# A change to a kernel

A Trainium2 kernel in raw Bass. Each change is traced through the code before it is run; then its result is given, and at the end why.

## The inputs

From the reference program:

~~~python
D_MODEL = 1024
BATCH = 1
SEQ = 256
DEPTH = 2
GRID_W = 64
CTX_LEN = 256
EPS = 1e-6
NEG_INF = -1e30
D_A = 1024
K_A = 3
N_HEADS = 8
N_KV = 2
HEAD_DIM = 128
GROUP = N_HEADS // N_KV
Q_W = N_HEADS * HEAD_DIM
KV_W = N_KV * HEAD_DIM
WINDOW = 128
BLOCK = 128
ROPE_THETA = 10000.0
D_C = 1024
K_C = 4
LRU_BLOCKS = 8
LRU_BS = D_C // LRU_BLOCKS
LRU_C = 8.0
D_D = 1024
K_D = 31
N_BRANCH = 4
D_FF = -(-8 * D_MODEL // (3 * 256)) * 256
SPLIT_SIZES = (D_A, D_A, D_A, Q_W, KV_W, KV_W, D_C, D_C, D_D, D_D, N_BRANCH * D_MODEL)
N_IN = 3 * D_A + Q_W + 2 * KV_W + 2 * D_C + 2 * D_D + N_BRANCH * D_MODEL
kernel_name = 'hybrid_parallel_dit_block'
_drawn_inputs = setup_inputs
def setup_inputs(seed: int = 0) -> dict:
    key = jax.random.key(seed)
    ks = iter(jax.random.split(key, 40))
    f32 = jnp.float32
    def nrm(shape, scale):
        return jax.random.normal(next(ks), shape, f32) * scale
    u = jax.random.uniform(next(ks), (DEPTH, 2, D_C), f32, 0.9, 0.999)
    s = u ** (1.0 / LRU_C)
    lam = jnp.log(s) - jnp.log1p(-s)
    return {
        'x': nrm((BATCH, SEQ, D_MODEL), 1.0),
        'c': nrm((BATCH, D_MODEL), 1.0),
        'ctx': nrm((BATCH, CTX_LEN, D_MODEL), 1.0),
        'c_ctx': nrm((D_MODEL,), 1.0),
        'w_mod': nrm((DEPTH, D_MODEL, 6 * D_MODEL), 0.5 * D_MODEL ** -0.5),
        'b_mod': nrm((DEPTH, 6 * D_MODEL), 0.02),
        'g_mix': 1.0 + nrm((DEPTH, D_MODEL), 0.02),
        'w_in': nrm((DEPTH, D_MODEL, N_IN), D_MODEL ** -0.5),
        'conv_a': nrm((DEPTH, K_A, D_A), K_A ** -0.5),
        'sink': nrm((DEPTH, N_HEADS), 0.5),
        'conv_c': nrm((DEPTH, K_C, D_C), K_C ** -0.5),
        'conv_c_b': nrm((DEPTH, D_C), 0.02),
        'lru_wa': nrm((DEPTH, 2, LRU_BLOCKS, LRU_BS, LRU_BS), LRU_BS ** -0.5),
        'lru_ba': nrm((DEPTH, 2, D_C), 0.02),
        'lru_wx': nrm((DEPTH, 2, LRU_BLOCKS, LRU_BS, LRU_BS), LRU_BS ** -0.5),
        'lru_bx': nrm((DEPTH, 2, D_C), 0.02),
        'lru_lam': lam,
        'conv_d': nrm((DEPTH, K_D, D_D), K_D ** -0.5),
        'conv_d_b': nrm((DEPTH, D_D), 0.02),
        'ln_d_g': 1.0 + nrm((DEPTH, D_D), 0.02),
        'ln_d_b': nrm((DEPTH, D_D), 0.02),
        'w_a_out': nrm((DEPTH, D_A, D_MODEL), D_A ** -0.5),
        'w_b_out': nrm((DEPTH, Q_W, D_MODEL), Q_W ** -0.5),
        'w_c_out': nrm((DEPTH, D_C, D_MODEL), D_C ** -0.5),
        'w_d_out': nrm((DEPTH, D_D, D_MODEL), D_D ** -0.5),
        'w_out': nrm((DEPTH, D_MODEL, D_MODEL), D_MODEL ** -0.5),
        'g_ffn': 1.0 + nrm((DEPTH, D_MODEL), 0.02),
        'w_ffn_in': nrm((DEPTH, D_MODEL, 2 * D_FF), D_MODEL ** -0.5),
        'w_ffn_out': nrm((DEPTH, D_FF, D_MODEL), D_FF ** -0.5),
        'g_final': 1.0 + nrm((D_MODEL,), 0.02),
    }
def setup_inputs(seed=0):
    import zlib
    import numpy as np
    out = dict(_drawn_inputs(seed))
    spreads = {}
    factors = {'g_mix': 3.714,
     'sink': 8.0,
     'lru_ba': 48.656,
     'lru_bx': 37.798,
     'conv_d_b': 38.489,
     'ln_d_g': 64.0,
     'ln_d_b': 64.0,
     'g_ffn': 7.502,
     'g_final': 8.419,
     'conv_c_b': 3.563}
    for name, (base, spread) in spreads.items():
        noise = np.random.default_rng([zlib.crc32(name.encode()), seed]).standard_normal(out[name].shape)
        drawn = base * np.exp(spread * noise) if base else spread * noise
        out[name] = jnp.asarray(drawn.astype(out[name].dtype))
    for name, factor in factors.items():
        out[name] = (out[name] * factor).astype(out[name].dtype)
    return out
~~~

## The kernel

This version passes the check below. Parts that the changes do not touch are left out, as marked.

~~~python
from contextlib import ExitStack
import numpy as np
import concourse.bass as bass
from concourse import mybir
P = 128
F32 = mybir.dt.float32
F32R = mybir.dt.float32r
ALU = mybir.AluOpType
ACT = mybir.ActivationFunctionType
AX = mybir.AxisListType
ds = bass.ds
DEPTH = 2
D = 1024
KC = D // P
NX = 256
NC = 256
NT = NX + NC
# ... lines 18 to 28 left out
HALF = SLAB // 2
# ... lines 30 to 103 left out
    def __init__(self, sem, names, base=0):
        self.sem = sem
# ... lines 106 to 109 left out
def build(nc, stream, modw, lruw, xT, cT, prm, rope, consts, outT):
    with ExitStack() as ctx:
# ... lines 112 to 141 left out
        LT = sb("LT", 5 * 16)
# ... lines 143 to 165 left out
        QL = [TMPR[:, (2 + s) * NT:(3 + s) * NT] for s in range(2)]
        MROW = [tmp(6, 0, NX), tmp(6, NX, NT)]
        ALT = [CD[:, 0:NT], tmp(2), CD[:, NT:2 * NT], tmp(3), tmp(5), tmp(6), PADA[:, 0:NT], PADA[:, NT:2 * NT]]
        KR = [CD[:, 4 * NT:5 * NT], CD[:, 5 * NT:6 * NT]]
        QR = [[S[:, (6 + t) * NT + s * NX:(6 + t) * NT + s * NX + NX] for t in range(2)] for s in range(2)]
        def lru(n, j, w=NT):
# ... lines 172 to 177 stand in the diff
            return PRM[:, ds(i + (l * NPRM + _cols[name]), n)] if not isinstance(i, int) else \
                PRM[:, l * NPRM + _cols[name] + i:l * NPRM + _cols[name] + i + n]
        def row(t, j, w=NT, a=0):
            return t[:, j * NT + a:j * NT + a + w] if isinstance(j, int) else t[:, ds(j * NT + a, w)]
        def urow(t, k, c, w=NX, a=0):
            at = k * UROW + c * (NX + 2) + a
# ... lines 184 to 190 left out
        def scratch(nm, k, c, c_all):
            if nm == "n1":
# ... lines 193 to 196 left out
        def normed(nm):
            return (HH, HL) if nm == "n1" else (ZH, ZL)
# ... lines 199 to 202 left out
        def bank(b, w=NT, a=0):
            return PS[:, b, a:a + w]
# ... lines 205 to 232 left out
        def stage_sems(l):
            a = {}
            def st(name, names=""):
                a[name] = Steps(sem(f"{name}_{l}"), names)
# ... lines 237 to 240 left out
            st("lam_a", "abs exp")
            st("lam_v", "pos den inv z z2 p6 p5 p4 p3 p2 p1 p0 log sp c0 c1 hb")
            first = " ".join(f"m0_{p} m1_{p} a0_{p} a1_{p}" for p in range(KC // 2)) if l == 0 else "m0 m1 a0 a1"
            st("mod_v", f"b2 {first} m2 m3 m4 m5 a2 a3 m6 m7" if l == 0 else f"b2 {first} a2")
            for nm in ("n1", "n2"):
                for eng in "apvhsg":
                    st(f"{nm}_{eng}")
# ... lines 248 to 255 left out
            both("ci_a", "r0 r1 i0 i1 t0 t1 a0 a1", KC)
            both("ci_s", "s0 s1", KC)
            both("ci_v", "iu0 iu1 w0 w1", KC)
            both("ci_r", "b0 b1 h0 h1 rec y", KC)
            st("ci_h", "zh")
            st("ci_l", "zl")
            st("ci_p", "gates")
            st("ac_a", "c" if l else "c zh")
            st("ac_v", "c0 c1 c2" if l else "c0 c1 c2 zl")
            st("cd")
# ... lines 266 to 268 left out
            st("ab_v", "p0 l0 l1" if l else "e0 e1 p0 p1 l0")
            for nm in ("co", "ao", "do"):
                both(f"{nm}_a", "sg", KC)
            st("bo_a", "sg")
            both("ao_v", "t", KC)
            both("do_v", "t", KC)
            st("bo_v", "s")
            again("kv_a", "c0 sw v0 v1 x0 x1 h0 h1")
            again("kv_v", "a0 a1 b0 s0 b1 s1 vl l0 l1")
            st("q_a", "sw x0 x1" if l == 0 else "sw")
            st("q_v", "a0 b0 s0 b1 s1")
            ctx_unit = l == 0
            st("di_qs")
            both("di_ql", "q", KC)
# ... lines 283 to 289 stand in the diff
            again("ln_v", " ".join([f"a{k}" for k in tiles[1:]] + ["mu"] + [f"c{k}" for k in tiles] + [f"v{k}" for k in tiles[1:]]
                                + ["rstd", "n0"]
                                + [f"n{k} s{k - 1}" for k in tiles if k > 0] + [f"s{KC - 1}"]))
            again("ln_a", " ".join([f"q{k}" for k in tiles] + ["rms"] + [f"g{k}" for k in tiles]))
            again("ln_p", "mean var")
            st("ln_h")
            st("ln_l")
            st("pad_v")
            st("ws_a")
            st("ws_v")
            for nm in ("wo", "fo"):
                st(f"{nm}_v", "x0")
# ... lines 302 to 318 left out
        def swap_home(l, n):
            return 6 if l and n == 3 else 6 + n % 2
        def head_query(l, n):
            return bank(swap_home(l, 0), NX) if l and n == 0 else row(CD, n, NX if l else NT)
# ... lines 323 to 391 left out
        def _(pool):
# ... lines 393 to 408 left out
            def norm_low(l, nm, c_all):
                for k in range(KC):
                    if nm == "n2" and l == 0 and k == KC - 1:
# ... lines 412 to 444 left out
        def _(pe):
# ... lines 446 to 650 left out
            for l in range(DEPTH):
                a = L[l]
                W = seqs_of(l) * NX
                if l > 0:
                    pe.wait_ge(a["mod_v"].sem, a["mod_v"].at(0, "m1"))
# ... lines 656 to 734 left out
                for n in range(HEADS):
# ... lines 736 to 747 left out
                    for x, steps in parts + [("", 2 * KC)]:
# ... lines 749 to 756 left out
                        if x == "s2":
                            pe.wait_ge(a["q_v"].sem, a["q_v"].at(2, "s1"))
                            scores(n, 2, kv, s)
                        elif x == "late":
                            if n == 1 and l:
                                pe.wait_ge(a["q_v"].sem, a["q_v"].at(2, "s1"))
                            weigh(n - 1, late, (n - 1) // (HEADS // KVH))
                        elif x:
                            if n == 0 and x == "o01":
                                pe.wait_ge(a["q_v"].sem, a["q_v"].at(3, "s1"))
# ... lines 767 to 792 left out
                stage_and_sums(l, "w_out", KC, lambda k: pe.wait_ge(a["ws_v"].sem, k + 1), l, "n2", W, W)
# ... lines 794 to 813 left out
        def _(act):
            def fn(out, in_, f, **kw):
                return nc.scalar.activation(out, in_, f, **kw)
            def high(m, s, halves=range(2), half=HALF):
                act.wait_ge(raw_loaded[s], 16 * m + 16)
                for h in halves:
                    x = slice(s * SLAB + h * half, s * SLAB + (h + 1) * half)
                    fn(WH[:, x], RAW[:, x], ACT.Copy).then_inc(hi_done[s], 1)
            def tiles(m, s, t=1):
                act.wait_ge(tile_done[s], 2 * m + (t + 1))
# ... lines 824 to 832 left out
            def stage(l, name, body, some=None, rows_first=False, opening=None):
                b, pairs = pair_base(l, name), dict(STAGES)[name] // 2
                last = (l, name) == (DEPTH - 1, STAGES[-1][0])
                def one(i, s, more=True, high_first=True, half=HALF):
                    if more:
                        tiles(i + b, s)
                    if high_first and more:
                        high(i + (b + 1), s, half=half)
                    all_out(act, l, name)
                    body(2 * i + s, s, i + b)
                    if not high_first and more:
                        high(i + (b + 1), s, half=half)
# ... lines 845 to 863 left out
            def stage_and_squares(l, name, after, nm, w):
                b, end = pair_base(l, name), (l, name) == (DEPTH - 1, STAGES[-1][0])
                table(ACT.Sqrt)
                for n in range(4):
                    i, s = n // 2, n % 2
                    if nm == "n2" and n == (2 if l else 3):
                        unscaled_high(l, range(4 if l else KC - 2), True)
                    if n < (2 if end else 3):
                        tiles(i + b, s)
                        high(i + b + 1, s, half=SHORT if name == LAST_OUT and n < 2 else HALF)
                    first = L[l][residual_of(name) + "_v"]
                    if nm == "n2" and n == 3 and l:
# ... lines 876 to 878 left out
                    if nm == "n2" and n == 3:
                        if l:
                            unscaled_high(l, range(KC - 2, KC - 1))
                        tiles(i + b, s)
                        high(i + b + 1, s, range(1))
                    out_of(act, l, name, n)
                    norm_squares(after, nm, w, range(2 * n + 1, 2 * n + 2))
                if nm == "n2":
# ... lines 887 to 903 left out
            def norm_root(l, nm, c_all):
                na, np_ = L[l][nm + "_a"].sem, L[l][nm + "_p"].sem
                act.wait_ge(np_, 1)
                fn(tmp(0, 0, c_all * NX // P), bank(7, c_all * NX // P), ACT.Sqrt, scale=1.0 / D, bias=EPSC).then_inc(na, 1)
# ... lines 908 to 939 left out
            table(ACT.Sqrt)
# ... lines 941 to 946 left out
            fn(tmp(0), bank(7), ACT.Sqrt, scale=1.0 / D, bias=EPSC).then_inc(L[0]["n1_a"].sem, 1)
            high(0, 0)
            for p in range(MOD_FIRST // 2):
                mod_copy(p, p)
                norm_high(0, "n1", 0, 2, range(2 * p, 2 * p + 2))
            for l in range(DEPTH):
# ... lines 953 to 955 left out
                if l > 0:
                    norm_root(l, "n1", 2)
                    high(pair_base(l, "c_in"), 1)
                    norm_high(l, "n1", 0, 2)
                else:
                    high(0, 1)
# ... lines 962 to 965 left out
                def front(n):
                    s, m = n % 2, b + n // 2
                    act.wait_ge(tile_done[s], 2 * m + 1)
                    fn(padded(n, 2), seqs(bank(2 * s), 2), ACT.Copy).then_inc(fa.sem, 1)
                    tiles(m, s)
                    act.wait_ge(slab_out[1 - s], m + (1 + s))
                    fn(tmp(4, 0, W), bank(2 * s + 1, W), ACT.Square).then_inc(fa.sem, 1)
# ... lines 973 to 979 stand in the diff
                    fn(seqs(tmp(4, 0, W), C), padded(n, C), ACT.Tanh, scale=GELU_C * GELU_A).then_inc(fa.sem, 1)
                def decays(n):
                    act.wait_ge(a["ci_p"].sem, n + 1)
                    if n > 1:
                        act.wait_ge(a["ci_l"].sem, n - 1)
                    for j, name in enumerate(("r", "i")):
                        for d in range(2):
                            out = lru(n, 2 * d + j)
                            fn(seqs(out, 2) if d else ctx_first(out), seqs(bank(4 + 2 * d + j), 2), ACT.Tanh, scale=0.5,
                               bias=hb(n + 16 * j + 8 * d)).then_inc(aa.sem, 1)
                    for d in range(2):
                        act.wait_ge(aa.sem, aa.at(n, f"r{d}"))
                        fn(lru(n, 4 + d), lru(n, 2 * d), ACT.Tanh, scale=lc(1, n, d), bias=lc(1, n, d)).then_inc(aa.sem, 1)
                    for d in range(2):
                        fn(lru(n, 6 + d), lru(n, 2 * d), ACT.Exp, scale=lc(0, n, d), bias=lc(0, n, d)).then_inc(aa.sem, 1)
                def z_high(n):
                    act.wait_ge(a["ci_r"].sem, a["ci_r"].at(n, "y"))
                    fn(row(ZH, n, W), lru(n, 5, W), ACT.Copy).then_inc(a["ci_h"].sem, 1)
                for n in range(KC):
# ... lines 999 to 1002 left out
                    high(m + 1, s)
# ... lines 1004 to 1014 left out
                tiles(b, 0)
# ... lines 1016 to 1018 left out
                high(b + 1, 0)
# ... lines 1020 to 1026 left out
                tiles(b, 1)
                for t in range(2):
                    fn(row(SR, 4 + t), bank(2 + t), ACT.Copy).then_inc(ks.sem, 1)
                high(b + 1, 1)
# ... lines 1031 to 1034 left out
                act.wait_ge(a["kv_v"].sem, a["kv_v"].at(0, "s1"))
# ... lines 1036 to 1042 left out
                def q_in(n, s, m):
                    qs = a["q_a"].sem
                    if n == 0:
                        act.wait_ge(a["kv_v"].sem, a["kv_v"].at(0, "s1"))
                    if n > 1:
                        act.wait_ge(a["q_v"].sem, a["q_v"].at(2 if n == 3 and l else n - 2, "s1"))
                    if n == 2 and l:
                        act.wait_ge(a["di_ql"].sem, a["di_ql"].at(0, "q"))
                    swapped(PS[:, 2 * s:2 * s + 2, :], swap_home(l, n)).then_inc(qs, 1)
# ... lines 1052 to 1056 left out
                dv, da, dp = a["di_v"], a["di_a"], a["di_p"]
# ... lines 1058 to 1060 left out
                for n in range(3):
                    tiles(b + n // 2, n % 2)
                    if l:
                        high(b + n // 2 + 1, n % 2, range(1))
                    q_in(n, n % 2, b + n // 2)
                    if n == 1:
                        act.wait_ge(a["q_v"].sem, a["q_v"].at(0, "s1" if l else "s0"))
                        stage_q(0, 0)
                    high(b + n // 2 + 1, n % 2, range(l, 2))
# ... lines 1070 to 1084 left out
                tiles(b + 1, 1)
                high(b + 2, 1)
# ... lines 1087 to 1097 left out
                def d_in(n, s, m, more=True):
                    def turned(u):
                        act.wait_ge(dp.sem, dp.at(n, f"t{u}"))
                        if u == 2:
                            act.wait_ge(dp.sem, dp.at(n, "o01"))
                        if (n, u) == (0, 1):
                            act.wait_ge(a["ci_l"].sem, KC)
                        fn(PTH[u % 2], bank(4 + u), ACT.Copy).then_inc(da.sem, 1)
# ... lines 1106 to 1109 left out
                        stage_q(n + 1, 1 - s)
                    if n > 0:
                        head_out(n - 1)
                    turned(0)
                    if units == 3:
                        probs(n, 2)
# ... lines 1116 to 1128 stand in the diff
                    d_in(n, n % 2, b + n // 2, more=n < KC - 1)
                head_out(KC - 1)
                table(ACT.Sigmoid)
                if l:
                    b = pair_base(l, "c_out")
                    act.wait_ge(a["di_z"].sem, a["di_z"].at(KC - 1, "z"))
                    for n in range(KC):
                        s, m = n % 2, b + n // 2
                        tiles(m, s)
                        high(m + 1, s)
# ... lines 1139 to 1141 left out
                else:
                    stage(l, "c_out", gate("co"), some=(0, 3))
                    b = pair_base(l, "c_out") + 3
                    tiles(b, 0)
                    high(b + 1, 0)
# ... lines 1147 to 1151 left out
                    tiles(b, 1)
                    gate("co")(KC - 1, 1, b)
                    high(b + 1, 1)
# ... lines 1155 to 1180 left out
                fn(tmp(5, 0, W), bank(5, W), ACT.Sqrt, scale=1.0 / D, bias=EPS4).then_inc(la.sem, 1)
                if l:
                    tiles(b, 0)
                    gate("ao")(4, 0, b)
                    high(b + 1, 0, range(1))
                for k in range(KC):
                    act.wait_ge(lv.sem, max(lv.at(0, f"n{k}"), lv.at(0, f"s{k - 2}") if k > 1 else 0))
                    fn(bank(5 + k % 2, W), row(CD, k, W), ACT.Sigmoid, bias=par(l, "ln_b", k)).then_inc(la.sem, 1)
                    if k == KC // 2 and l == 0:
                        tiles(b, 0)
                        high(b + 1, 0)
                    if l and k == 1:
                        high(b + 1, 0, range(1, 2))
                    if l and k == 5:
                        tiles(b, 1)
                        high(b + 1, 1, range(1))
# ... lines 1197 to 1199 left out
                tiles(b, 1)
                high(b + 1, 1, range(l, 2))
                gate("ao")(5, 1, b)
                b = pair_base(l, "a_out") + 3
                tiles(b, 0)
                high(b + 1, 0)
# ... lines 1206 to 1210 left out
                tiles(b, 1)
                gate("ao")(KC - 1, 1, b)
                high(b + 1, 1)
                stage(l, "d_out", gate("do"), some=(0, 3))
                b = pair_base(l, "d_out") + 3
                for s in range(2):
# ... lines 1217 to 1221 left out
                    tiles(b, s)
                    if s:
                        gate("do")(6 + s, s, b)
                        high(b + 1, s)
                    else:
                        high(b + 1, s)
# ... lines 1228 to 1230 left out
                stage_and_squares(l, "w_out", l, "n2", W)
                m = pair_base(l, "ff_in0")
                norm_root(l, "n2", C)
                if l == 0:
                    table(ACT.Sigmoid)
                high(m, 1, range(1, 2))
                def next_high():
                    tiles(m, 0)
                    high(m + 1, 0, range(1))
                turns = (3, 5) if l else (5, 6)
                norm_high(l, "n2", 24, C, between={turns[0]: next_high,
                                                   turns[1]: lambda: high(m + 1, 0, range(1, 2))})
# ... lines 1243 to 1246 left out
                for f in range(len(FF_PARTS)):
# ... lines 1248 to 1252 left out
                    def unscaled_in(m):
                        tiles(m, 0)
                        for c in range(C):
                            ue = a["un_e"]
                            act.wait_ge(ue.sem, ue.at(0, f"r0{c}"))
# ... lines 1258 to 1269 left out
            fn(tmp(0, 0, NX // P), bank(7, NX // P), ACT.Sqrt, scale=1.0 / D, bias=EPSC).then_inc(fin_a, 1)
            diagonals(fin_v, NX // P)
        @block.vector
        def _(dve):
            V = nc.vector
            def tt(out, x, y, op):
                return V.tensor_tensor(out, x, y, op)
            def stt(out, x, sc, y, op0, op1):
                return V.scalar_tensor_tensor(out, x, sc, y, op0, op1)
            def ts(out, x, s1, s2, op0, op1=None):
                return V.tensor_scalar(out, x, s1, s2, op0, op1) if op1 is not None else V.tensor_scalar(out, x, s1, None, op0)
            MUL, ADD, SUB, MAX = ALU.mult, ALU.add, ALU.subtract, ALU.max
# ... lines 1282 to 1319 left out
            def unit_part(w, c):
# ... lines 1321 to 1342 left out
                V.tensor_reduce(ACROSS[:, at:at + 16], flipped.rearrange("p (b x) -> p b x", x=32), AX.X, ADD).then_inc(unit_sum, 1)
# ... lines 1344 to 1350 left out
            def low(m, s, half=HALF):
                dve.wait_ge(hi_done[s], 2 * m + 2)
                x = slice(s * SLAB + half, s * SLAB + 2 * half)
                tt(WL[:, x], RAW[:, x], WH[:, x].bitcast(F32), SUB).then_inc(lo_done[1][s], 1)
            def z_low(n, w, src, at=0, zh=ZH, zl=ZL):
                return tt(row(zl, n, w, at), src, row(zh, n, w, at).bitcast(F32), SUB)
            def decay_rates(l):
                la, lv = L[l]["lam_a"], L[l]["lam_v"]
                k0, y, pos, z, z2 = (LT[:, 0:16], LT[:, 16:32], LT[:, 32:48], LT[:, 48:64], LT[:, 64:80])
                dve.wait_ge(la.sem, 2)
                ts(pos, par(l, "lam", 0, 16), -1.0, 0.0, MUL, MAX).then_inc(lv.sem, 1)
                ts(k0, y, 2.0, None, ADD).then_inc(lv.sem, 1)
                dve.wait_ge(lv.sem, lv.at(0, "den"))
                V.reciprocal(z, k0).then_inc(lv.sem, 1)
                dve.wait_ge(lv.sem, lv.at(0, "inv"))
                tt(z, z, y, MUL).then_inc(lv.sem, 1)
                dve.wait_ge(lv.sem, lv.at(0, "z"))
                tt(z2, z, z, MUL).then_inc(lv.sem, 1)
                dve.wait_ge(lv.sem, lv.at(0, "z2"))
                ts(k0, z2, 1.0 / 15, None, MUL).then_inc(lv.sem, 1)
                for j in range(6, 0, -1):
                    dve.wait_ge(lv.sem, lv.at(0, f"p{j}"))
                    stt(k0, k0, 1.0 / (2 * j + 1), z2, ADD, MUL).then_inc(lv.sem, 1)
                dve.wait_ge(lv.sem, lv.at(0, "p0"))
                stt(k0, k0, 1.0, z, ADD, MUL).then_inc(lv.sem, 1)
                dve.wait_ge(lv.sem, lv.at(0, "log"))
                stt(k0, k0, 2.0, pos, MUL, ADD).then_inc(lv.sem, 1)
                dve.wait_ge(lv.sem, lv.at(0, "sp"))
                for j, f in enumerate((-4.0, 2.0)):
                    ts(LC[:, 16 * j:16 * j + 16], k0, f, None, MUL).then_inc(lv.sem, 1)
                ts(HB, par(l, "ba", 0, 32), 0.5, None, MUL).then_inc(lv.sem, 1)
# ... lines 1382 to 1395 left out
            for l in range(DEPTH):
# ... lines 1397 to 1400 left out
                def modulation(j, lo, n, vectors=2):
                    dve.wait_ge(mod_cols, MOD_FIRST // 2 + j + 1)
                    for c in range(vectors):
                        tt(MOD[:, c * 48 + lo:c * 48 + lo + n[c]], PS[:, 4, c * n[0]:c * n[0] + n[c]],
                           par(l, "b_mod", lo, n[c]), ADD).then_inc(mv.sem, 1)
                def amplitudes(which, g, off, after, last, vectors=2):
                    dve.wait_ge(mv.sem, mv.at(0, after))
                    for c in range(vectors):
                        stt(AMP[:, (2 * which + c) * KC:(2 * which + c + 1) * KC],
                            MOD[:, c * 48 + off:c * 48 + off + KC], 1.0, par(l, g, 0, KC), ADD, MUL).then_inc(mv.sem, 1)
                    dve.wait_ge(mv.sem, mv.at(0, last))
                ts(BD2[:, :], par(l, "conv_d_b", 0, KC), 2.0, None, MUL).then_inc(mv.sem, 1)
# ... lines 1413 to 1417 left out
                if l == 0:
# ... lines 1419 to 1427 left out
                    for p in range(KC // 2):
                        dve.wait_ge(mod_cols, p + 1)
                        for c in range(2):
                            tt(MOD[:, c * 48:c * 48 + 16].rearrange("p (h n) -> p h n", h=2)[:, :, 2 * p:2 * p + 2],
                               PS[:, 4, 0:32].rearrange("p (h n c) -> p c h n", h=2, c=2)[:, c, :, 2 * p:2 * p + 2],
                               par(l, "b_mod", 0, 16).rearrange("p (h n) -> p h n", h=2)[:, :, 2 * p:2 * p + 2], ADD).then_inc(mv.sem, 1)
                        dve.wait_ge(mv.sem, mv.at(0, f"m1_{p}"))
                        for c in range(2):
                            stt(AMP[:, c * KC + 2 * p:c * KC + 2 * p + 2], MOD[:, c * 48 + 8 + 2 * p:c * 48 + 10 + 2 * p], 1.0,
                                par(l, "g_mix", 2 * p, 2), ADD, MUL).then_inc(mv.sem, 1)
# ... lines 1438 to 1441 left out
                        def first_low(k, c):
                            dve.wait_ge(na, KC + 1 + 2 * k + c + 1)
                            stt(row(HL, k, NX, c * NX), row(S, k, NX, c * NX), MOD[:, c * 48 + k:c * 48 + k + 1],
                                row(HH, k, NX, c * NX).bitcast(F32), ADD, SUB).then_inc(nh, 1)
# ... lines 1446 to 1456 left out
                else:
                    modulation(3, 0, (48, 16))
                    amplitudes(0, "g_mix", 8, "m1", "a1")
                    amplitudes(1, "g_ffn", 32, "a1", "a2", vectors=1)
                    dve.wait_ge(pads_cleared, 2)
                def norm(nm, which, shift, c_all):
# ... lines 1463 to 1472 left out
                    def lows(k):
                        for c in [c for c in range(c_all) if not on_gpsimd(k, c, c_all)]:
                            dve.wait_ge(na, KC + 1 + k * c_all + c + 1)
                            stt(row(rest, k, NX, c * NX), scratch(nm, k, c, c_all),
                                MOD[:, c * 48 + shift + k:c * 48 + shift + k + 1],
                                row(rounded, k, NX, c * NX).bitcast(F32), ADD, SUB).then_inc(nh, 1)
# ... lines 1479 to 1483 left out
                if l > 0:
                    inverse_root("n1", 2)
                    norm("n1", 0, 0, 2)
                def conv(out, src_at, n, c, name, taps, step, first_bias=None, some=None):
                    o = seqs(out, c)
                    for k in some or range(taps):
                        src, w = src_at(k - taps // 2), par(l, name, n + 8 * k)
                        if k == 0 and first_bias is not None:
                            ins = ts(o, src, w, first_bias, MUL, ADD)
                        elif k == 0:
                            ins = ts(o, src, w, None, MUL)
                        else:
                            ins = stt(o, src, w, o, MUL, ADD)
                        step(k, ins)
                av, aa = a["ci_v"], a["ci_a"]
                fa, fv = a["cf_a"], a["cf_v"]
                ar = a["ci_r"]
                def lows(n):
                    s, m = n % 2, b + n // 2
                    for h in range(2):
                        dve.wait_ge(hi_done[s], 2 * m + (h + 1))
                        x = slice(s * SLAB + h * HALF, s * SLAB + (h + 1) * HALF)
                        tt(WL[:, x], RAW[:, x], WH[:, x].bitcast(F32), SUB).then_inc(lo_done[h][s], 1)
                def front(n):
# ... lines 1508 to 1512 left out
                    def tap(k, ins):
                        ins.then_inc(fv.sem, 1)
                        if k == 0 and n > 2:
                            z_out(n - 3)
# ... lines 1517 to 1519 left out
                    stt(padded(n, C), seqs(tmp(4, 0, W), C), 1.0 / GELU_A, seqs(bank(2 * s + 1, W), C), ADD, MUL).then_inc(fv.sem, 1)
                def gelu(n):
                    s = n % 2
                    dve.wait_ge(fa.sem, fa.at(n, "th"))
                    stt(padded(n, C), seqs(tmp(4, 0, W), C), 1.0, seqs(bank(2 * s + 1, W), C), ADD, MUL).then_inc(slab_out[s], 1)
                def weights(n):
                    for d in range(2):
                        dve.wait_ge(aa.sem, aa.at(n, f"i{d}"))
                        u, i = tmp(n % 2), lru(n, 2 * d + 1)
                        stt(seqs(i, 2), seqs(i, 2), 1.0, seqs(u, 2) if d else ctx_first(u), ADD, MUL).then_inc(av.sem, 1)
                def sums(n):
                    for d in range(2):
                        dve.wait_ge(aa.sem, aa.at(n, f"a{d}"))
                        dve.wait_ge(av.sem, av.at(n, f"iu{d}"))
                        x = lru(n, 2 * d + 1)
                        stt(x, lru(n, 6 + d), 1.0, x, ADD, MUL).then_inc(av.sem, 1)
                def driven(n, d):
                    return bank(4 + d) if n == KC - 1 else lru(n, 2 * d + 1)
                def drives(n):
# ... lines 1539 to 1545 stand in the diff
                        h, x, c = lru(n, 4 + d), driven(n, d), lru(n, 6 + d)
                        if d:
                            h, x, c = h[:, ::-1], x[:, ::-1], c[:, ::-1]
                        V.tensor_tensor_scan(h, c, x, 0.0, MUL, ADD).then_inc(ar.sem, 1)
                def outputs(n):
                    dve.wait_ge(ar.sem, ar.at(n, "h1"))
                    tt(seqs(lru(n, 0, W), C), ctx_first(lru(n, 4))[:, 0:C], seqs(lru(n, 5, W), C), ADD).then_inc(ar.sem, 1)
                    dve.wait_ge(ar.sem, ar.at(n, "rec"))
                    dve.wait_ge(slab_out[n % 2], b + n // 2 + 2)
                    stt(seqs(lru(n, 5, W), C), seqs(lru(n, 0, W), C), 0.25, padded(n, C), MUL, MUL).then_inc(ar.sem, 1)
                def z_out(n):
                    dve.wait_ge(a["ci_h"].sem, n + 1)
                    z_low(n, W, lru(n, 5, W)).then_inc(a["ci_l"].sem, 1)
# ... lines 1559 to 1572 left out
                z_out(KC - 3)
# ... lines 1574 to 1578 left out
                z_out(KC - 2)
                def gated(which, first=False, at=0):
                    def body(n, s, m):
                        sa = a[which + "_a"]
                        dve.wait_ge(sa.sem, sa.at(n, "sg"))
                        if first:
                            tt(row(S, n, W), tmp(at + s, 0, W), bank(2 * s + 1, W), MUL).then_inc(slab_out[s], 1)
                        else:
                            sv = a[which + "_v"]
                            dve.wait_ge(slab_out[1 - s], m + (1 + s))
                            tt(bank(7, W), tmp(s, 0, W), bank(2 * s + 1, W), MUL).then_inc(sv.sem, 1)
                            dve.wait_ge(sv.sem, sv.at(n, "t"))
                            tt(row(S, n, W), row(S, n, W), bank(7, W), ADD).then_inc(slab_out[s], 1)
                    return body
                def cosines(sa, sv, n, s, out):
                    for t in range(2):
                        dve.wait_ge(sa.sem, sa.at(n, f"x{t}" if "x0" in sa.names else "sw"))
                        tt(out(t), bank(2 * s + t, NX), COS, MUL).then_inc(*((slab_out[s], 1) if t else (sv.sem, 1)))
                def turned(sv, sa, n, home, out, total=None):
                    dve.wait_ge(sa.sem, sa.at(n, "sw"))
                    for t in range(2):
                        turn = bank(home, NX, t * NX)
                        tt(turn, turn, SIN, MUL).then_inc(sv.sem, 1)
                        dve.wait_ge(sv.sem, sv.at(n, f"b{t}"))
                        tt((total or out)(t), out(t), turn, ADD).then_inc(sv.sem, 1)
# ... lines 1604 to 1607 left out
                for t in range(2):
# ... lines 1609 to 1612 left out
                    tt(KT[t][:, 0:NX], KR[t][:, 0:NX], COS, MUL).then_inc(kv.sem, 1)
                turned(kv, ks, 0, 6, lambda t: KT[t][:, 0:NX])
                for t in range(2):
                    dve.wait_ge(ks.sem, ks.at(0, f"v{t}"))
                    tt(row(SR, 6 + t), bank(2 + t), row(SR, 4 + t).bitcast(F32), SUB).then_inc(*((slab_out[1], 1) if t else (kv.sem, 1)))
                for t in range(2):
                    dve.wait_ge(ks.sem, ks.at(0, f"h{t}"))
                    tt(KL[t], KT[t], KH[t].bitcast(F32), SUB).then_inc(kv.sem, 1)
                def query(n, t):
                    return row(CD, 2 * n + t, NX)
                def q_low(n):
                    s = n % 2
                    dve.wait_ge(a["di_qs"].sem, n + 1)
                    tt(QL[s][:, 0:W], head_query(l, n), QH[s][:, 0:W].bitcast(F32), SUB).then_inc(a["di_ql"].sem, 1)
                b = pair_base(l, "c_in")
                for n in range(3):
# ... lines 1629 to 1631 left out
                    cosines(a["q_a"], a["q_v"], n, n % 2, lambda t: query(n, t))
                    turned(a["q_v"], a["q_a"], n, swap_home(l, n), lambda t: query(n, t),
                           lambda t: head_query(l, n)[:, 0:NX] if t == 0 and n == 0 else query(n, t))
# ... lines 1635 to 1641 left out
                dv, da = a["di_v"], a["di_a"]
# ... lines 1643 to 1646 left out
                def maxima(n, u):
                    sink = par(l, "sink", n)
                    def step(ins, name):
                        ins.then_inc(dv.sem, 1)
                        dve.wait_ge(dv.sem, dv.at(n, name))
                    mx, mm_, nm, _, es, _, _ = scalars(u)
                    dve.wait_ge(a["di_s"].sem, a["di_s"].at(n, f"s{u}"))
                    if u < 2:
                        far = bank(4 + u, P, (1 - u) * P)
                        step(tt(far, far, TRI[u], ADD), f"k{u}")
                        step(V.reduce_max(mx, bank(4 + u), AX.X), f"m{u}")
                    else:
                        step(V.reduce_max(mx, seqs(bank(6), 2), AX.X), "m2")
                    step(ts(mm_, mx, SCALE, sink, MUL, MAX), f"s{u}")
                    ts(nm, mm_, -1.0, None, MUL).then_inc(dv.sem, 1)
                    ts(es, mm_, -1.0, sink, MUL, ADD).then_inc(dv.sem, 1)
                def normalised(n, u):
                    def step(ins, name):
                        ins.then_inc(dv.sem, 1)
# ... lines 1666 to 1672 stand in the diff
                    else:
                        for j in range(2):
                            h = PR[0][:, j]
                            ts(h, h, SM[:, 14 * u + 12 + j:14 * u + 13 + j], None, MUL).then_inc(dv.sem, 1)
                for u in range(2):
                    maxima(0, u)
                for u in range(2):
                    normalised(0, u)
                if units == 3:
# ... lines 1682 to 1691 stand in the diff
                def d_in_slab(n, s, m):
                    if n > 0:
                        for u in range(2):
                            maxima(n, u)
                        for u in range(2):
                            normalised(n, u)
# ... lines 1698 to 1703 left out
                        turned_low(n, 1)
                        if n < HEADS - 1:
                            q_low(n + 1)
                        turned_low(n, 2)
                    else:
                        if n < HEADS - 1:
# ... lines 1710 to 1715 stand in the diff
                b = pair_base(l, "d_in")
                for n in range(KC):
                    d_in_slab(n, n % 2, n // 2 + b)
                def conv_d(taps):
                    sv = a["cd"].sem
                    for i, k in taps:
                        for t in range(2):
# ... lines 1723 to 1728 left out
                            if k == 0:
                                ins = ts(out, padded(j, C, -(TAPS_D // 2)), w, BD2[:, j:j + 1], MUL, ADD)
                            else:
                                ins = stt(out, padded(j, C, k - TAPS_D // 2), w, acc, MUL, ADD)
# ... lines 1733 to 1750 left out
                for n in range(KC):
# ... lines 1752 to 1758 left out
                    tt(part, tmp(s, 0, W), bank(2 * s + 1, W), MUL).then_inc(slab_out[s], 1)
                    conv_d(taps[-1:])
                    dve.wait_ge(slab_out[s], m + 2)
                    tt(row(S, n, W), row(S, n, W), part, ADD).then_inc(a["bo_v"].sem, 1)
# ... lines 1763 to 1765 left out
                for n in range(KC):
# ... lines 1767 to 1772 left out
                    tt(seq[:, 0:C, PAD:PAD + NX], seqs(tmp(s, 0, W), C), seqs(bank(2 * s + 1, W), C), MUL)\
                        .then_inc(slab_out[s], 1)
                    conv_d(taps[1:2])
                    for k in range(TAPS_A):
# ... lines 1777 to 1784 left out
                        (stt(o, src, w, acc, MUL, ADD) if k else ts(o, src, w, None, MUL)).then_inc(sv.sem, 1)
# ... lines 1786 to 1792 left out
                for n in range(KC // 2):
# ... lines 1794 to 1797 left out
                    if l:
# ... lines 1799 to 1801 left out
                        for t in range(2):
                            tt(bank(6 + t, W), bank(2 * s + t, W), row(S, 2 * n + t, W, NX), MUL)\
                                .then_inc(*((slab_out[s], 1) if t else (sv.sem, 1)))
                    else:
                        dve.wait_ge(a["ac_v"].sem, a["ac_v"].at(2 * n + 1, "zl"))
                        for t in range(2):
                            tt(tmp(2 * s + t, 0, W), row(ZH, 2 * n + t, W).bitcast(F32), row(ZL, 2 * n + t, W).bitcast(F32), ADD)\
                                .then_inc(sv.sem, 1)
                        for t in range(2):
                            dve.wait_ge(sv.sem, sv.at(n, f"e{t}"))
                            tt(tmp(2 * s + t, 0, W), bank(2 * s + t, W), tmp(2 * s + t, 0, W), MUL).then_inc(sv.sem, 1)
# ... lines 1813 to 1819 left out
                def row_sums(name, at, part):
                    for k in range(1, KC):
# ... lines 1822 to 1825 left out
                        tt(seqs(tmp(4, 0, W) if k == KC - 1 else part, C), at(0) if k == 1 else seqs(part, C), at(k), ADD)\
# ... lines 1827 to 1831 left out
                ts(bank(4, W), bank(4, W), 1.0 / D, None, MUL).then_inc(lv.sem, 1)
                dve.wait_ge(lv.sem, lv.at(0, "mu"))
                for k in range(KC):
                    tt(row(CD, k, W), row(CD, k, W), bank(4, W), SUB).then_inc(lv.sem, 1)
# ... lines 1836 to 1843 left out
                def ln_gate(k):
                    dve.wait_ge(la.sem, la.at(0, f"g{k}"))
                    stt(row(CD, k, W), row(CD, k, W), par(l, "ln_b", k), bank(5 + k % 2, W), ADD, MUL)\
# ... lines 1847 to 1907 left out
                def added_and_summed(name, gt, after, nm):
# ... lines 1909 to 1912 left out
                    def summed(k):
# ... lines 1914 to 1916 left out
                        tt(row(S, 0, W) if k == end else bank(7, W), bank(7, W), row(S, k, W), ADD).then_inc(part, 1)
# ... lines 1918 to 1942 left out
                def unscaled_low(rows, shifts=False):
                    uh, ul = a["un_h"], a["un_l"]
                    if shifts:
                        for c in range(C):
                            dve.wait_ge(uh.sem, uh.at(0, f"s{c}"))
                            tt(ushift(HL, c), shift_of(c), ushift(HH, c).bitcast(F32), SUB).then_inc(ul.sem, 1)
                    for k in rows:
                        for c in range(C):
                            dve.wait_ge(uh.sem, uh.at(0, f"k{k + (k in (0, 2, 4)) * l}c{c}"))
                            if l:
                                tt(urow(HL, k, c), bank(6, NX, (k % 2) * NX), urow(HH, k, c).bitcast(F32), SUB).then_inc(ul.sem, 1)
# ... lines 1954 to 1959 left out
                for f in range(len(FF_PARTS)):
                    fa, fv = a[f"fi{f}_a"], a[f"fi{f}_v"]
                    def ff_in(n, s, m):
                        dve.wait_ge(fa.sem, fa.at(n, "sg"))
                        tt(tmp(2 + s, 0, W), tmp(s, 0, W), bank(2 * s, W), MUL).then_inc(fv.sem, 1)
                        dve.wait_ge(fv.sem, fv.at(n, "p"))
                        dve.wait_ge(slab_out[1 - s], m + (1 + s))
                        tt(bank(7, W), tmp(2 + s, 0, W), bank(2 * s + 1, W), MUL).then_inc(fv.sem, 1)
                        dve.wait_ge(fa.sem, fa.at(n, "zh"))
                        z_low(n, W, bank(7, W), zh=HH, zl=HL).then_inc(slab_out[s], 1)
                    def unscaled_in():
                        ue = a["un_e"]
                        for t in range(2):
                            for c in range(C):
                                ts(SM[:, 2 * t + c:2 * t + c + 1], ubank(t, c, 1, NX), 1.0, None, MUL).then_inc(ue.sem, 1)
                        dve.wait_ge(a["un_h"].sem, a["un_h"].at(0, "root"))
                        for t in range(2):
                            for c in range(C):
                                tt(ubank(t, c), ubank(t, c), tmp(1, c * NX, (c + 1) * NX), MUL).then_inc(ue.sem, 1)
# ... lines 1979 to 1985 left out
                        dve.wait_ge(ue.sem, ue.at(0, f"r1{C - 1}"))
# ... lines 1987 to 2048 left out
def constants():
# ... lines 2050 to 2053 left out
    ar, ac = row_[:, None] * inv, col[:, None] * inv
# ... lines 2055 to 2099 left out
~~~

## The check

Each version is built for the chip and then run in the instruction-level simulator with its race detector on. The run must end, and the outputs must be finite and agree with the reference within bounds. A version can fail by a data race, a semaphore race, a deadlock, NaN or inf, wrong values, a read of memory that it has not written, or a refusal by the build. The simulator fills memory that was never written with NaN and refuses most reads of bytes that still belong to an earlier tile.

## Change 1, to the kernel above

~~~diff
--- before.py
+++ after.py
@@ -172,6 +172,8 @@
             if n == KC - 1 and j in (0, 2):
                 return row(CD, KC - 2 + j // 2, w)
             return (ALT[j] if n % 2 else S[:, j * NT:(j + 1) * NT])[:, 0:w]
+        def root_home(n, d):
+            return bank(4 + d) if n == KC - 1 else lru(n, 2 * d)
         def ctx_first(ap):
             return ap.rearrange("p (c t) -> p c t", c=2)[:, ::-1]
         def par(l, name, i=0, n=1):
@@ -283,7 +285,7 @@
             st("di_l", "p0 p1 p2" if ctx_unit else "p0 p1")
             st("di_a", "p0 e0 p1 e1 t0 " + ("p2a p2 e2 " if ctx_unit else "") + "t1 " + ("t2 " if ctx_unit else "") + "th")
             both("di_z", "z", KC)
-            st("di_v", "k0 m0 s0 n0 f0 k1 m1 s1 n1 f1 d0 r0 q0 d1 r1 q1 " + ("m2 s2 n2 f2 d2 r2 q2a q2" if ctx_unit else ""))
+            st("di_v", "k0 m0 s0 n0 f0 k1 m1 s1 n1 f1 d0 r0 q0 d1 r1 q1 " + ("m2 s2 n2 f2 d2a d2 r2 q2a q2" if ctx_unit else ""))
             st("di_s", " ".join(f"s{u}" for u in range(2 + ctx_unit)))
             st("di_p", " ".join(x for x, _ in ATTENTION[l] if x[0] in "to"))
             tiles = range(KC)
@@ -973,7 +975,7 @@
                 def roots(n):
                     for d in range(2):
                         act.wait_ge(aa.sem, aa.at(n, f"a{d}"))
-                        fn(lru(n, 2 * d), lru(n, 4 + d), ACT.Sqrt).then_inc(a["ci_s"].sem, 1)
+                        fn(root_home(n, d), lru(n, 4 + d), ACT.Sqrt).then_inc(a["ci_s"].sem, 1)
                 def gelu(n):
                     s = n % 2
                     act.wait_ge(fv.sem, fv.at(n, "p"))
@@ -1116,13 +1118,9 @@
                     turned(1)
                     if units == 3:
                         turned(2)
-                    if l > 0:
-                        tiles(m, s)
-                        high(m + 1, s)
                     tiles(m, s)
                     fn(padded(n, C), seqs(bank(2 * s + 1, W), C), ACT.Tanh, scale=0.5).then_inc(da.sem, 1)
-                    if l == 0:
-                        high(m + 1, s)
+                    high(m + 1, s)
                 b = pair_base(l, "d_in")
                 act.wait_ge(a["q_v"].sem, a["q_v"].at(2, "s1"))
                 for n in range(KC):
@@ -1539,7 +1537,7 @@
                     for d in range(2):
                         dve.wait_ge(a["ci_s"].sem, a["ci_s"].at(n, f"s{d}"))
                         dve.wait_ge(av.sem, av.at(n, f"w{d}"))
-                        tt(driven(n, d), lru(n, 2 * d + 1), lru(n, 2 * d), MUL).then_inc(ar.sem, 1)
+                        tt(driven(n, d), lru(n, 2 * d + 1), root_home(n, d), MUL).then_inc(ar.sem, 1)
                 def scans(n):
                     for d in range(2):
                         dve.wait_ge(ar.sem, ar.at(n, f"b{d}"))
@@ -1666,7 +1664,9 @@
                         dve.wait_ge(dv.sem, dv.at(n, name))
                     _, _, _, dn, es, d2, rd = scalars(u)
                     dve.wait_ge(da.sem, da.at(n, f"e{u}"))
-                    step(tt(d2, dn, es, ADD), f"d{u}")
+                    if u == 2:
+                        step(ts(d2[:, 0:1], dn[:, 0:1], es[:, 0:1], None, ADD), "d2a")
+                    step(ts(d2[:, u // 2:], dn[:, u // 2:], es[:, u // 2:], None, ADD), f"d{u}")
                     step(V.reciprocal(rd, d2), f"r{u}")
                     if u < 2:
                         ts(PR[u], seqs(bank(4 + u), 2) if l and n == 0 else PR[u], rd, None, MUL).then_inc(dv.sem, 1)
@@ -1682,10 +1682,10 @@
                     maxima(0, 2)
                 dve.wait_ge(tile_done[1], 2 * (pair_base(l, "q") + 1) + 2)
                 cosines(a["q_a"], a["q_v"], 3, 1, lambda t: query(3, t))
-                turned(a["q_v"], a["q_a"], 3, swap_home(l, 3), lambda t: query(3, t))
                 if units == 3:
+                    turned(a["q_v"], a["q_a"], 3, swap_home(l, 3), lambda t: query(3, t))
                     normalised(0, 2)
-                z_out(KC - 1)
+                    z_out(KC - 1)
                 def turned_low(n, u):
                     dve.wait_ge(da.sem, da.at(n, f"t{u}"))
                     tt(PTL[u % 2], bank(4 + u), PTH[u % 2].bitcast(F32), SUB).then_inc(a["di_l"].sem, 1)
@@ -1710,6 +1710,9 @@
                             q_low(n + 1)
                         for u in range(2):
                             turned_low(n, u)
+                        if n == 0:
+                            turned(a["q_v"], a["q_a"], 3, swap_home(l, 3), lambda t: query(3, t))
+                            z_out(KC - 1)
                     dve.wait_ge(tile_done[s], 2 * m + 2)
                     dve.wait_ge(da.sem, da.at(n, "th"))
                     stt(padded(n, C), padded(n, C), 1.0, seqs(bank(2 * s, W), C), ADD, MUL).then_inc(slab_out[s], 1)
~~~

### Trace

1. The hunks in diff order.
- (a) New `root_home(n, d)`: `bank(4 + d)` for n = 7, else `lru(n, 2 * d)`.
- (b) `di_v` gains the step name `d2a` in the three-unit layout (l = 0).
- (c) ACT `roots` writes `root_home`: PSUM banks 4 and 5 for n = 7 in place of CD rows 6 and 7.
- (d) ACT `d_in`: the l > 0 branch with `tiles` and `high` ahead of the Tanh goes. `high(m + 1, s)` now follows the Tanh for both layers.
- (e) DVE `drives` reads `root_home`.
- (f) DVE `normalised`: `tensor_tensor` becomes `tensor_scalar` with `es` as a pointer scalar, split in two for u = 2.
- (g) DVE: `turned(..., 3, ...)` and `z_out(KC - 1)` before the attention loop run only under `units == 3`.
- (h) DVE `d_in_slab`, two-unit branch: the same two calls are added at n = 0 after both `turned_low(n, u)`.

2. Hunks (a), (c), (e). Could the root for n = 7 overwrite gate values still to be read? `decays(7)` reads `bank(4 + 2 * d + j)`: bank 4 for r0, bank 5 for i0. `roots` does `act.wait_ge(aa.sem, aa.at(n, f"a{d}"))`. The `ci_a` order is r0 r1 i0 i1 t0 t1 a0 a1, so count a0 lies past r0 and i0, and both bank reads are finished. For n = 0 and n = 6 the location is unchanged, `lru(n, 2 * d)`.

3. `drives(7)` becomes out `bank(4 + d)`, in0 `lru(7, 2d + 1)` in SBUF, in1 `bank(4 + d)`. The Trainium skill's PSUM page allows a VectorE instruction one PSUM tensor input, and only one is given. The writes are fp32 and full width. DVE waits `ci_s` at `s{d}` first, so ACT's write is done. `outputs(7)` writes `lru(7, 0)` only after `h1`, which follows both drives, hence both Exp reads by ACT. The scans already read banks 4 and 5 at n = 7, and the PE's next use of those banks is in lines left out. Nothing printed is broken here.

4. Hunks (b) and (f). For u < 2, `u // 2` is 0, so the slices are whole and one increment is made, `d0` or `d1`. For u = 2, column 0 increments `d2a`, then column 1 increments `d2`: two increments against two names, each waited on by `step`. `normalised` waits `e{u}` from ACT before reading `dn`. The scalars are [P, 1] slices, a legal `tensor_scalar` operand. The definition of `scalars` is left out, but `14 * u + 12 + j` for j in 0, 1 shows two columns for `rd` at u = 2. Counts agree.

5. Hunk (d). The removed block held one wait, `tiles(m, s)`, and one `high`. The same `tiles(m, s)` precedes the Tanh and `high` follows it. For l = 1, s = 0, n = 0 one `high` is still made per slab, so `hi_done` totals are unchanged. The Tanh no longer stands behind the copy. DVE's `th` wait is served earlier, if anything.

6. Hunks (g) and (h), who waits for what was moved. For l = 0, `ctx_unit` gives units 3 and the order stays `cosines`, `turned`, `normalised(0, 2)`, `z_out(7)`. For l = 1 there are two units, shown by the `di_a` names p0 e0 p1 e1 t0 t1 th. The DVE order is now `cosines(3)`, then `d_in_slab(0)`: `q_low(1)`, `turned_low(0, 0)`, `turned_low(0, 1)`, `turned(3)`, `z_out(7)`.

7. `turned(3)` supplies `q_v.at(3, "s1")`. The PE waits for it only where `if n == 0 and x == "o01"` holds. Does that stop the PE before t0 and t1? ATTENTION's order is left out. At l = 0 ACT waits `o01` only for u = 2, the reuse of `PTH[0]`, which suggests t0 and t1 come before o01. On that order this wait alone would close, and the question stays with the unseen list.

8. `z_out(7)` supplies the last increment of `ci_l`. `z_out(n)` ends `.then_inc(a["ci_l"].sem, 1)`, once per n. Calls: `z_out(n - 3)` for n = 3..7 gives 0..4, then `z_out(KC - 3)`, `z_out(KC - 2)` and `z_out(KC - 1)`. Before the last call the count is 7, after it 8.

9. Who waits for 8 during the attention? In ACT `d_in`, `turned(u)`:
`if (n, u) == (0, 1):` / `act.wait_ge(a["ci_l"].sem, KC)` / `fn(PTH[u % 2], bank(4 + u), ACT.Copy).then_inc(da.sem, 1)`.
There is no condition on l. With KC = 8, ACT at n = 0, u = 1 stops until `ci_l` is 8, and only then makes the increment `t1` of `di_a`.

10. What does DVE need before its eighth `ci_l` increment in layer 1? `turned_low(0, 1)` begins with `dve.wait_ge(da.sem, da.at(n, f"t{u}"))`. For n = 0 the names p0 e0 p1 e1 t0 t1 put t1 at the sixth increment. ACT has made at most five: p0, e0, p1, e1, t0. The sixth is the copy behind the `ci_l` wait.

11. Can another increment meet either wait? `th`, the next `di_a` name, comes after `turned(1)` in ACT's own stream, so it cannot stand in. Every printed increment of `ci_l` is in `z_out`, and the semaphore belongs to layer 1's own `stage_sems`, so layer 0's counts do not carry over. DVE's stream is in order and `z_out(7)` sits behind `turned_low(0, 1)`. The cycle is closed: ACT at 7 of 8 on `ci_l`, DVE at 5 of 6 on `di_a`.

12. Is this reached, with nothing failing earlier? Layer 0 keeps the old order and its changed arithmetic is sound by steps 2 to 5. In layer 1, c_in and the query stages do not depend on the moved calls before head 0. The first head then stops for certain on every schedule. The PE's order around `o01` is only a second possible stop at the same place. The forecast is a hang in layer 1's first attention head, with ACT and DVE each waiting for the other.

Verdict before the run: it deadlocks (chance of passing: 3 in 100).

### Result

The version deadlocked.

~~~text
DeadlockException: Deadlock detected!
simulate(): machine quiescent with 29 timeline(s) still parked — deadlock:
  core 0 I-12775: parked on SemWait { wait: SyncWait { sync_type: semaphore, id: 225, ant_name: Some("ci_l_1"), wait_mode: sem_ge_imm, wait_value: Some(8), wait_reg: None }, receive_overhead_ns: 8 }
  core 0 I-17315: parked on SemWait { wait: SyncWait { sync_type: semaphore, id: 237, ant_name: Some("di_a_1"), wait_mode: sem_ge_imm, wait_value: Some(6), wait_reg: None }, receive_overhead_ns: 7 }
[cut]
~~~

## Trying a fix

Steps 8 to 11 found this fault: `ci_l_1` parked at 8 is ACT's `turned(1)`, `di_a_1` parked at 6 is DVE's `turned_low(0, 1)`. The list is cut. The repair must supply `z_out(KC - 1)` ahead of the attention loop in layer 1 too; `turned` stays moved.

~~~diff
--- before.py
+++ after.py
@@ -1686,5 +1686,5 @@
                     turned(a["q_v"], a["q_a"], 3, swap_home(l, 3), lambda t: query(3, t))
                     normalised(0, 2)
-                    z_out(KC - 1)
+                z_out(KC - 1)
                 def turned_low(n, u):
                     dve.wait_ge(da.sem, da.at(n, f"t{u}"))
@@ -1713,5 +1713,4 @@
                         if n == 0:
                             turned(a["q_v"], a["q_a"], 3, swap_home(l, 3), lambda t: query(3, t))
-                            z_out(KC - 1)
                     dve.wait_ge(tile_done[s], 2 * m + 2)
                     dve.wait_ge(da.sem, da.at(n, "th"))
~~~

The eighth `ci_l` increment now precedes every `turned_low`, so ACT passes its wait and makes `t1`; the total stays 8 in each layer. The open risk is `turned` for n = 3, still after `turned_low(0, 1)`: a PE that waits at `o01` before issuing t1 would stop. Weighing both units needs both transposes, so t1 likely comes first. A race over bank 6 that the deadlock hid is the smaller risk. Chance of passing: 77 in 100.

The patched version passed the check.

The patched version passed, so the run confirms the cure of the cycle; it was not run on a chip. The try's "must supply ... ahead of the attention loop" is too strong: in layer 1, `z_out(KC - 1)` at n = 0 just before `turned_low(0, 1)` would also precede DVE's wait for `t1`; that place was not run. The patch gives up only that call's late place. That t1 comes before `o01` was a guess at the left-out `ATTENTION`.

## Why change 1 failed

The deciding rule is in the code: each queue's wait precedes the increment that the other needs. The ACT wait for `KC` stands in the passing kernel too. It was harmless there because `z_out(KC - 1)` ran before the attention loop in both layers, ahead of every `turned_low`. A chip would hang too (not run); the Trainium skill's page on debugging hangs lists unsatisfiable semaphore waits as a cause.

The trace in hindsight. The forecast of the trace was right, and steps 8 to 11, which decided it, hold.

Step 7 rested on the left-out list `ATTENTION` and guessed that t0 and t1 come before `o01`. The patched version keeps `turned(..., 3, ...)` after both `turned_low` calls in layer 1 and still ends, so that placement does not deadlock by itself, and the second possible stop named in step 12 is absent there. Step 3 left the PE's next use of banks 4 and 5 open, and step 4 inferred the columns of `scalars`; the patched version keeps both changes, which settles them for the simulator only.

To carry over. When a call that makes a semaphore increment is moved later on one queue, find every wait on other queues that counts this increment, and check whether the moved call now stands behind a wait that those queues serve, directly or through others, only afterwards. Check this separately for each layer's branch.
